# A change to a kernel

A Trainium2 kernel in raw Bass. Each change is traced through the code before it is run; then its result is given, and at the end why.

## The inputs

From the reference program:

~~~python
D_MODEL = 1024
BATCH = 1
SEQ = 256
DEPTH = 2
SSM_HEAD_DIM = 64
SSM_HEADS = D_MODEL // SSM_HEAD_DIM
SSM_WIDTH = SSM_HEADS * SSM_HEAD_DIM
SSM_GROUPS = 2
SSM_STATE = 128
SSM_CONV = 7
SSM_CHUNK = 128
ATTN_HEAD_DIM = 64
ATTN_HEADS = D_MODEL // ATTN_HEAD_DIM
ATTN_KV_HEADS = ATTN_HEADS // 4
ATTN_WIDTH = ATTN_HEADS * ATTN_HEAD_DIM
KV_WIDTH = ATTN_KV_HEADS * ATTN_HEAD_DIM
WINDOW = 128
ATTN_BLOCK = 128
KEY_SPAN = ATTN_BLOCK + 2 * WINDOW
REL_BUCKETS = 32
REL_MAX_DIST = 128
MIX_WIDTH = SSM_WIDTH + ATTN_WIDTH
D_FF = 256 * ((8 * D_MODEL // 3 + 255) // 256)
FFN_CONV = 3
NORM_EPS = 1e-6
BC_WIDTH = SSM_GROUPS * SSM_STATE
CONV_CH = SSM_WIDTH + 2 * BC_WIDTH
Z_END = SSM_WIDTH
XBC_END = Z_END + CONV_CH
DT_END = XBC_END + 2 * SSM_HEADS
Q_END = DT_END + ATTN_WIDTH
K_END = Q_END + KV_WIDTH
IN_COLS = K_END + KV_WIDTH
DEPTH_2 = 4
N_MIXERS = 4
N_CONV_LAYERS = (DEPTH_2 + 3) // 4
N_HGRN_LAYERS = (DEPTH_2 + 2) // 4
N_MLSTM_LAYERS = (DEPTH_2 + 1) // 4
def setup_inputs(seed=0):
    out = dict(first_inputs(seed))
    for name, value in second_inputs(seed + 1).items():
        if name != "x":
            out[name + "_2"] = value
    return out
def setup_inputs(seed=0):
    import zlib
    import numpy as np
    out = dict(_drawn_inputs(seed))
    spreads = {}
    factors = {'conv_b': 3.465,
     'attn_sink': 8.0,
     'ffn_conv_b': 7.838,
     'ffn_conv_b_2': 6.284,
     'cc_b_pw1_2': 8.0,
     'cc_dw_b_2': 7.736,
     'cc_ln_g_2': 5.485,
     'cc_ln_b_2': 8.0,
     'cc_b_pw2_2': 3.581,
     'hg_lb_logits_2': 8.0,
     'hg_norm_g_2': 8.0,
     'ml_conv_b_2': 8.0,
     'ml_w_gates_2': 6.057,
     'ml_norm_g_2': 7.621,
     'ml_skip_2': 8.0}
    for name, (base, spread) in spreads.items():
        noise = np.random.default_rng([zlib.crc32(name.encode()), seed]).standard_normal(out[name].shape)
        drawn = base * np.exp(spread * noise) if base else spread * noise
        out[name] = jnp.asarray(drawn.astype(out[name].dtype))
    for name, factor in factors.items():
        out[name] = (out[name] * factor).astype(out[name].dtype)
    return out
~~~

## The kernel

This version passes the check below. Parts that the changes do not touch are left out, as marked.

~~~python
import itertools
from contextlib import ExitStack
import numpy as np
import concourse.bass as bass
from concourse import mybir
F32 = mybir.dt.float32
I32 = mybir.dt.int32
ALU = mybir.AluOpType
ACT = mybir.ActivationFunctionType
AX = mybir.AxisListType.X
P = 128
T = 256
NT = T // P
D = 1024
KD = D // P
# ... lines 16 to 27 left out
DFF = 2816
FT = DFF // P
L1, L2 = 2, 4
# ... lines 31 to 50 left out
RING = 5
# ... lines 52 to 54 left out
ADA_COLS = 6 * D // P
ADA_UNITS = 6 * D // UC
FAST_FROM = 2
FAST_GATES = False
FORM_SLOTS = 4
# ... lines 60 to 90 left out
class Signals:
    def __init__(self, sem):
# ... lines 93 to 108 left out
        self.unit_used = sem("unit_used")
# ... lines 110 to 223 left out
        self.form_first = sem("form_first")
        self.form_third = sem("form_third")
        self.form_last = sem("form_last")
        self.tform_ready = sem("tform_ready")
        self.mid_ready = sem("mid_ready")
        self.mid_read = sem("mid_read")
        self.corner_read = sem("corner_read")
def weight_plan(a):
    phases, units, jobs = {}, [0], [0]
    def job(phase, sources):
        made = []
        for src, kt in sources:
# ... lines 236 to 252 left out
    for l in range(L1):
# ... lines 254 to 271 left out
        made = [[] for _ in parts]
# ... lines 273 to 324 left out
def build(nc, a, out):
    with ExitStack() as ctx:
        def sb(name, shape, dt=F32):
            return ctx.enter_context(nc.sbuf_tensor("sb_" + name, [P] + shape, dt))
        def sem(name):
            return ctx.enter_context(nc.semaphore(name))
# ... lines 331 to 368 left out
        ada = sb("ada", [L2, ADA_COLS])
        lb = sb("lb", [2, KD])
        lnp = sb("lnp", [2, 4, KD])
        bmean = sb("bmean", [2 * L2])
# ... lines 373 to 377 left out
        small = sb("small", [256])
# ... lines 379 to 393 left out
        L = [ctx.enter_context(nc.psum_tensor(f"job_bank{i}", [P, 512], F32)) for i in range(4)]
        M = [ctx.enter_context(nc.psum_tensor(f"mix_bank{i}", [P, 512], F32)) for i in range(4)]
        s = Signals(sem)
        unit_in = [sem(f"unit_in{i}") for i in range(RING)]
        ada_in = [sem(f"ada_in{i}") for i in range(ADA_RING)]
        bank_read = [sem(f"bank_read{i}") for i in range(4)]
# ... lines 400 to 419 left out
        first_w = small[:, 128:128 + KD]
# ... lines 421 to 423 left out
        ms_tok = small[:, 80:80 + NT]
        rs_tok = small[:, 84:84 + NT]
# ... lines 426 to 435 left out
        mx = small[:, 0:48].rearrange("p (v b e j) -> p v b e j", b=2, e=2, j=NT)
        ffn = Place(keep.at)
        fact = ffn(FT, T)
# ... lines 439 to 444 left out
        wforms = arena[:, 0:FORM_SLOTS * FORMS * half_k * P]\
            .rearrange("p (s f k c) -> p s f k c", f=FORMS, k=half_k, c=P)
        assert FORM_SLOTS * FORMS * half_k * P <= keep.at
        hform = t2[:, :, :].rearrange("p k t -> p (k t)").rearrange("p (f k c) -> p f k c", f=4, c=P)
        wide = ada_w.rearrange("p u k c -> p (u k c)")
        fform = [wide[:, 4 * P * 4 * i:4 * P * (4 * i + kt // 2)].rearrange("p (f k c) -> p f k c", f=4, c=P)
                 for i, kt in enumerate((8, 8, 6))]
# ... lines 452 to 458 stand in the diff
        assert cc.at <= keep.at
        cc = Place(keep.at)
        cc_gate = cc(KD, T)
        cc_u = cc(KD, CC_U)
        cc_v = cc(KD, T)
        cc_u4 = cc(CC_PE_TILES, 4, CC_U4)
        hg = Place(0)
# ... lines 466 to 472 left out
        hms = small[:, 96:112]
# ... lines 474 to 476 left out
        lbe = hg(L2, KD)
        lbs = small[:, 160:160 + 4 * KD].rearrange("p (l k) -> p l k", k=KD)
# ... lines 479 to 492 left out
        ml_ct = small[:, 64:64 + NT * ML_HEADS].rearrange("p (j h) -> p j h", h=ML_HEADS)
        sbk = Place(0)
        sb_q, sb_k, sb_v, sb_o = sbk(KD, T), sbk(KD, T), sbk(NT, D), sbk(KD, T)
        sb_z, sb_ee, sb_sp = ([sbk(2, 3, P) for _ in range(2)] for _ in range(3))
        sb_a = [sbk(2, 3, P) for _ in range(PAIRS)]
        fin_g, fin_b = fin_rows[:, 0:D], fin_rows[:, D:2 * D]
        fin_v = small[:, 128:160].rearrange("p (v j) -> p v j", j=NT)
        def fin_bank(k, j):
            b = [L[job[0] % 4] for job in glu_jobs(2, L2 - 1)[2]]
# ... lines 502 to 506 left out
        PC = {n: PAR0[n] for n, _ in PAR_ROWS}
        def pcol(name, at):
            return par[:, PC[name] + at:PC[name] + at + 1]
        def slot(unit):
            return ring[:, unit % RING, :, :]
        landed, got, units = {}, [0] * RING, []
        for _, made in jobs:
            for unit, src, kt in made:
                units.append((unit, src, kt))
        for unit, src, kt in sorted(units, key=lambda u: u[0]):
            got[unit % RING] += 16 * len(pieces(slot(unit), src))
            landed[unit] = got[unit % RING]
        def pair(bank):
            return bank[:, :].rearrange("p (t n) -> p t n", t=2)
        def quad(bank):
            return bank[:, :].rearrange("p (t n) -> p t n", t=4)
        def done_units(job):
            return job[1][-1][0] + 1
        def read_out(eng, job):
            eng.wait_ge(bank_read[job[0] % 4], job[0] // 4 + 1)
        def glu_jobs(stack, l):
            up = plan[((f"glu{stack}", l), "up")]
            return up[0::2], up[1::2], plan[((f"glu{stack}", l), "down")]
# ... lines 530 to 536 stand in the diff
        def form_slot(unit):
            return wforms[:, form_no[unit] % FORM_SLOTS, :, :, :]
        def form_free(eng, unit):
            if form_no[unit] >= FORM_SLOTS:
                eng.wait_ge(s.unit_used, fast_units[form_no[unit] - FORM_SLOTS][0] + 1)
        def tform_no(l, u=None):
            return 3 * (4 * (l - FAST_FROM) + (0 if u is None else u + 1))
        def corners(unit, kt):
            w, n = slot(unit), kt // 2
            return w[:, 0:n, 0:P], w[:, n:kt, 0:P], w[:, 0:n, P:UC], w[:, n:kt, P:UC]
        def products(eng, stack, l, i):
            if stack == 1:
                read_out(eng, glu_jobs(1, l)[1][i])
            else:
                eng.wait_ge(s.act_ready, FT // 2 * l + i + 1)
# ... lines 552 to 571 left out
        def _(sp):
# ... lines 573 to 588 left out
            held = plan["pw1"][-1][1][-1][0] + RING
            for unit, src, kt in sorted(units, key=lambda u: u[0]):
                if unit == held:
# ... lines 592 to 600 left out
                if unit >= RING:
                    sp.wait_ge(s.unit_used, unit - RING + 1)
                for dst, part in pieces(slot(unit)[:, 0:kt, 0:width(src)], src):
                    sp.dma_start(dst, part).then_inc(unit_in[unit % RING], 16)
# ... lines 605 to 611 left out
        def _(pool):
            count = [0]
            def step(ins):
                count[0] += 1
                ins.then_inc(s.pool_step, 1)
                pool.wait_ge(s.pool_step, count[0])
# ... lines 618 to 719 left out
                    src = bass.AP(dw_dram.tensor, r * KD, [[row, 32], [32 * row, 4], [1, CC_W4]])
                    pool.dma_start(cc_w4[32 * r:32 * r + 32, :, :], src).then_inc(s.dw4_in, 16)
            def tap_weights():
                pool.wait_ge(s.dw4_in, 64)
                for n in range(CC_PE_TILES):
                    m = CC_DVE_TILES + n
                    taps = cc_w4[:, :, m:m + 4 * (CC_ROUNDS - 1) * KD + 1:4 * KD].rearrange("p g j -> p j g")
# ... lines 727 to 738 stand in the diff
                    ssd_rows(layer)
                pool.wait_ge(s.tail_x, 2 * layer + 1)
                if layer == L2 - 1:
                    gate_loads()
                if layer == L1 - 1:
                    tap_loads()
                for c in range(ADA_UNITS):
                    if layer == L1 - 1 and c == 8:
                        tap_weights()
                    if layer == L2 - 1 and c == 8:
# ... lines 749 to 761 left out
                                             blk_mask[:, :].unsqueeze(2).to_broadcast([P, P // BLK, BLK]), ALU.mult)
                ins.then_inc(s.bd_ready, 1)
            pool.wait_ge(s.rows_ready, L1 + 1)
            pool.dma_start(ml_dram.rearrange("h (r t) -> h r t", t=T), ml_row[0:ML_HEADS, 5:7, :])\
                .then_inc(s.row_out, 16)
            pool.wait_ge(s.row_out, 16 * (L1 + 1))
            for b in range(2):
# ... lines 769 to 780 stand in the diff
            def parts(job, rhs, ready=None, tokens=False):
                j, made = job
                bank = pair(L[j % 4])
                if j >= 4:
                    pe.wait_ge(bank_read[j % 4], j // 4)
                k0, kn = 0, sum(kt for _, _, kt in made)
                for unit, src, kt in made:
                    pe.wait_ge(unit_in[unit % RING], landed[unit])
                    w = slot(unit)
                    n = width(src)
                    for t in range(1 if n < UC else 2):
                        for k in range(kt):
# ... lines 793 to 801 left out
                            mm = pe.matmul(o, st, mv, start=(k0 + k == 0 and t == 0), stop=(k0 + k == kn - 1),
                                           skip_group_check=True)
                            if k == kt - 1 and t == (0 if n < UC else 1):
                                mm.then_inc(s.unit_used, 1)
                            yield
                    k0 += kt
            def fill(stream, n=None):
                for _ in itertools.islice(stream, n):
# ... lines 810 to 827 left out
            def half_steps(job, rhs, half, ready=None, bank=None, hooks={}):
                j, made = job
                if half == 0 and j >= 4:
                    pe.wait_ge(bank_read[j % 4], j // 4)
                o = pair(L[j % 4] if bank is None else bank)
                c = slice(half * P, (half + 1) * P)
                k0, kn = 0, sum(kt for _, _, kt in made)
                issued = 0
                for unit, _, kt in made:
                    if half == 0:
                        pe.wait_ge(unit_in[unit % RING], landed[unit])
                    w = slot(unit)
                    order = itertools.product(range(kt), range(2)) if ready else\
                        ((k, t) for t in range(2) for k in range(kt))
                    for k, t in order:
                        if ready and t == 0:
                            ready(k0 + k)
                        mm = pe.matmul(o[:, t, c], w[:, k, t * P:(t + 1) * P], rhs(k0 + k)[:, c],
                                       start=(k0 + k == 0 and t == 0 and (half == 0 or bank is not None)),
                                       stop=(k0 + k == kn - 1), skip_group_check=True)
# ... lines 848 to 850 left out
                        if half and issued == 2 * (k0 + kt):
                            mm.then_inc(s.unit_used, 1)
# ... lines 853 to 858 left out
            def quarter(o, st, mv, first=False):
                n = mv.shape[1]
                for k in range(n):
                    mm = pe.matmul(o, st[:, k, :], mv[:, k, :], start=(first and k == 0), stop=(k == n - 1),
                                   skip_group_check=True)
                return mm
            def first_products(job, u, rows, forms, n_t):
                j, made = job
                unit, _, kt = made[u]
                bank, f = quad(L[j % 4]), form_no[unit]
                if u == 0 and j >= 4:
                    pe.wait_ge(bank_read[j % 4], j // 4)
                pe.wait_ge(unit_in[unit % RING], landed[unit])
                a11, _, a21, _ = corners(unit, kt)
                quarter(bank[:, 3, :], a11, rows[:, 0:kt // 2, 0:P], u == 0)
                pe.wait_ge(s.form_first, f + 1)
                pe.wait_ge(s.tform_ready, n_t + 1)
                quarter(bank[:, 1, :], form_slot(unit)[:, 0, 0:kt // 2, :], forms[:, 0, :, :])
                pe.wait_ge(s.form_third, f + 1)
                pe.wait_ge(s.tform_ready, n_t + 2)
                mm = quarter(bank[:, 2, :], a21, forms[:, 2, :, :])
                if u == len(made) - 1:
                    mm.then_inc(s.mid_ready, 1)
            def cross_products(job, u, rows):
                unit, _, kt = job[1][u]
                _, a12, _, _ = corners(unit, kt)
                quarter(quad(L[job[0] % 4])[:, 0, :], a12, rows[:, kt // 2:kt, 0:P])
            def last_products(job, u, rows, forms, n_t, cross=True):
                unit, _, kt = job[1][u]
                bank = quad(L[job[0] % 4])
                _, _, _, a22 = corners(unit, kt)
                if u == 0:
                    pe.wait_ge(s.mid_read, fast_no[job[0]] + 1)
                if cross:
                    cross_products(job, u, rows)
                pe.wait_ge(s.form_last, form_no[unit] + 1)
                pe.wait_ge(s.tform_ready, n_t + 3)
                sums = form_slot(unit)
                quarter(bank[:, 3, :], sums[:, 1, 0:kt // 2, :], forms[:, 1, :, :])
                quarter(bank[:, 1, :], sums[:, 2, 0:kt // 2, :], rows[:, kt // 2:kt, P:T])
                quarter(bank[:, 2, :], a22, forms[:, 3, :, :]).then_inc(s.unit_used, 1)
            def x_sums(half):
                c = slice(half * P, (half + 1) * P)
                pe.wait_ge(s.acc_ready, due(s.acc_ready))
                pe.matmul(M[half][:, 0:P], ones[:, :], t1[:, 2, c], start=True, stop=True, skip_group_check=True)
            def square_sums(norm, half):
# ... lines 905 to 907 left out
                pe.matmul(M[half][:, at:at + P], ones[:, :], t1[:, 0, c], start=(norm != "mean"), stop=True,
                          skip_group_check=True).then_inc(s.stat_ready, 1)
            def whole_sums(half):
# ... lines 911 to 915 left out
                pe.matmul(M[1][:, c], pick[:, 0, :], part, start=(half == 0), stop=True, skip_group_check=True)
                pe.matmul(M[1][:, T + half * P:T + (half + 1) * P], pick[:, 1, :], part, start=False, stop=True,
                          skip_group_check=True).then_inc(s.stat_ready, 1)
# ... lines 919 to 957 left out
            def last_tail(jobs_, rhs):
# ... lines 959 to 964 left out
                pe.wait_ge(s.tail_x, 2 * L1 + 2 * L2)
                turn_final((6, 7), (1,)).then_inc(s.fin_turned, 1)
            def fast_glu(l, before, ns):
                gates, values, downs = glu_jobs(2, l)
# ... lines 969 to 971 left out
                held = None
                for job in ups[2:]:
                    if job[0] in fast_no:
                        first_products(job, 0, *over_h)
                        if held:
                            last_products(held, 0, *over_h)
                        held = job
# ... lines 979 to 981 left out
                    if held:
                        last_products(held, 0, *over_h)
                        held = None
                    fill(stream)
                def over_f(u):
                    return fact[:, 8 * u:min(8 * u + 8, FT), :], fform[u], tform_no(l, u)
# ... lines 988 to 1008 stand in the diff
                for u in range(3):
                    last_products(d1, u, *over_f(u))
                last = l == L2 - 1
                if last:
                    read_out(pe, d0)
                    turn_final((0, 1), range(NT))
                first_products(d2, 1, *over_f(1))
                first_products(d2, 2, *over_f(2))
                def row_of(k):
                    return fact[:, k, :]
                tail = half_steps(d3, row_of, 0)
                fill(tail, 2 * KD)
                for u in range(3):
                    last_products(d2, u, *over_f(u))
                if last:
                    read_out(pe, d1)
# ... lines 1025 to 1028 left out
                if last:
                    last_tail(downs, row_of)
                else:
                    tail_rest(downs, row_of, "mean")
            def glu(stack, l, before, ns):
                gates, values, downs = glu_jobs(stack, l)
                if stack == 2 and l >= FAST_FROM:
# ... lines 1036 to 1057 left out
                project(downs, lambda k: fact[:, k, :], act_first, kind, 1, conditioning if cond else None)
# ... lines 1059 to 1063 left out
            pe.transpose(L[1][:, 0:L1 * KD], rows[0:L1 * KD, 0, :], ident[0:L1 * KD, 0:L1 * KD]).then_inc(s.x_turned, 1)
# ... lines 1065 to 1070 left out
            for j in range(NT):
                pe.wait_ge(s.rstd_tok, 2 + j)
                mm = pe.matmul(L[2][:, j * P:(j + 1) * P], ones[:, :], rs_diag[:, j, :], start=True, stop=True)
            mm.then_inc(s.x_turned, 1)
            pe.wait_ge(s.early_rows_in, 16 * (EARLY_LOADS - 1))
            for b in range(EARLY_BATCHES):
                mm = turn_rows(b, L[3], b)
# ... lines 1078 to 1087 left out
            def first_sums():
# ... lines 1089 to 1093 left out
                pe.matmul(M[2][:, 0:2 * L2 * KD], ones[:, :],
                          par[:, PC["post_ln_b_2"]:PC["post_ln_b_2"] + 2 * L2 * KD],
                          start=True, stop=True).then_inc(s.rel_turned, 1)
            for l in range(L1):
# ... lines 1098 to 1107 left out
                else:
                    xbc_jobs = plan[("xbc", l)]
                    heads(xbc_jobs[:4] + plan[("dt", l)] + xbc_jobs[4:], "square", glu_jobs(1, l - 1)[2], 1)
# ... lines 1111 to 1155 left out
                def gated_stats(g):
                    j = out1[g][0]
                    pe.wait_ge(bank_read[j % 4], j // 4)
# ... lines 1159 to 1188 left out
                def attn_out(p):
# ... lines 1190 to 1192 left out
                    else:
                        pe.wait_ge(bank_read[out1[-1][0] % 4], out1[-1][0] // 4)
                    for kt in range(NT):
                        for e in range(2):
                            g = p // 4 * 2 + e
                            mm = pe.matmul(out_bank[e * HD:(e + 1) * HD, 0:T], v1[:, kt, g * HD:(g + 1) * HD],
                                           ptbuf[:, p % 2, e, kt, :], start=(kt == 0), stop=(kt == NT - 1),
                                           skip_group_check=True)
# ... lines 1201 to 1203 left out
                def mixed_part(i, u):
                    j, made = out1[i]
                    bank = pair(L[j % 4])
                    unit = made[u][0]
                    if u == 0:
                        pe.wait_ge(bank_read[j % 4], j // 4)
                        if i < GROUPS:
                            pe.wait_ge(s.gstd_ready, GROUPS * l + i + 1)
                    pe.wait_ge(unit_in[unit % RING], landed[unit])
                    for t in range(2):
                        for k in range(KD):
# ... lines 1215 to 1219 left out
                            mm = pe.matmul(bank[:, t, :], slot(unit)[:, k, t * P:(t + 1) * P], mixed(u * KD + k),
                                           start=(u == 0 and k == 0 and t == 0), stop=(u == 1 and k == KD - 1),
                                           skip_group_check=True)
                            if k == KD - 1 and t == 1:
                                mm.then_inc(s.unit_used, 1)
# ... lines 1225 to 1413 left out
            def mixed_pair(n):
# ... lines 1415 to 1437 left out
                if n == 0:
                    pe.matmul(M[3][:, 0:T], zero_row[:, 0:P], ml_xc[:, 0, :], start=True, stop=False,
                              skip_group_check=True)
# ... lines 1441 to 1472 left out
            def ml_values(i):
# ... lines 1474 to 1479 left out
                pe.matmul(M[1][:, 0:T], ones[:, :], ml_s[:, i % 2, 0, :], start=True, stop=False,
                          skip_group_check=True)
                pe.matmul(M[1][:, P:T], ones[:, :], ml_s[:, i % 2, 1, P:T], start=False, stop=True,
                          skip_group_check=True)
                for k in range(4):
                    o = pair(M[2 + k // 2])[:, k % 2, :]
                    c0 = (4 * i + k) * P
                    pe.matmul(o, ml_v[:, 0, c0:c0 + P], ml_s[:, i % 2, 0, :], start=(k % 2 == 0), stop=False,
                              skip_group_check=True)
                    mm = pe.matmul(o[:, P:T], ml_v[:, 1, c0:c0 + P], ml_s[:, i % 2, 1, P:T], start=False, stop=True,
                                   skip_group_check=True)
# ... lines 1491 to 1530 left out
            def later_sums(g):
# ... lines 1532 to 1534 left out
                for e in range(2):
                    bank, sp_ = quad(M[2 + e]), sb_sp[g % 2][:, e, :, :]
                    pe.matmul(bank[:, 0:2, :], from_s[:, :], sp_[:, 0:2, :], start=True, stop=False,
                              skip_group_check=True)
                    pe.matmul(bank[:, 1, :], ones[:, :], sp_[:, 2, :], start=False, stop=True, skip_group_check=True)
                    mm = pe.matmul(bank[:, 2, :], from_s[:, :], sp_[:, 2, :], start=False, stop=True,
                                   skip_group_check=True)
                mm.then_inc(s.la_ready, 1)
            def stick_out(g):
# ... lines 1544 to 1550 left out
                for e in range(2):
                    hd = slice((2 * g + e) * HD, (2 * g + e + 1) * HD)
                    pe.matmul(o[e][:, 0:T].rearrange("p (t n) -> p t n", t=2), sb_v[:, 0, hd], sb_a[g][:, e, 0:2, :],
                              start=True, stop=False, skip_group_check=True)
                for e in range(2):
                    hd = slice((2 * g + e) * HD, (2 * g + e + 1) * HD)
                    mm = pe.matmul(o[e][:, P:T], sb_v[:, 1, hd], sb_a[g][:, e, 2, :], start=False, stop=True,
                                   skip_group_check=True)
# ... lines 1559 to 1561 left out
            heads(sb_first[:3], "mean", glu_jobs(2, 2)[2], 1)
# ... lines 1563 to 1581 left out
        def _(act):
            due = Due()
            count = [0]
            def step(ins):
                count[0] += 1
                ins.then_inc(s.act_step, 1)
            def settle():
                act.wait_ge(s.act_step, count[0])
            def out_of(job, dst, func=ACT.Copy):
                act.wait_ge(s.unit_used, done_units(job))
                act.activation(dst, pair(L[job[0] % 4]), func).then_inc(bank_read[job[0] % 4], 1)
# ... lines 1593 to 1625 left out
            def keep_mid(job):
                n = fast_no[job[0]]
                act.wait_ge(s.mid_ready, n + 1)
                if n >= 2:
                    read_out(act, fast_jobs[n - 2])
                act.activation(parts_kept[:, n % 2, 0:3 * P], L[job[0] % 4][:, P:4 * P], ACT.Copy).then_inc(s.mid_read, 1)
            def keep_corner(job):
                act.wait_ge(s.unit_used, done_units(job))
                act.activation(parts_kept[:, fast_no[job[0]] % 2, 3 * P:4 * P], L[job[0] % 4][:, 3 * P:4 * P], ACT.Copy)\
                   .then_inc(s.corner_read, 1)
            def fast_glu(l):
                gates, values, downs = glu_jobs(2, l)
# ... lines 1638 to 1641 left out
                held = None
                act.wait_ge(s.pads_ready, due(s.pads_ready))
                for i, (g, u) in enumerate(zip(gates, values)):
                    for at, job in ((0, g), (2, u)):
                        if job[0] in fast_no:
                            keep_mid(job)
                            if held:
                                keep_corner(held)
                            if at == 0 and i > 1:
                                pass
                            held = job
                            continue
                        if held:
                            keep_corner(held)
                            held = None
                        if at == 0 and i >= 2:
                            products(act, 2, l, i - 2)
# ... lines 1659 to 1671 stand in the diff
                keep_mid(d2)
                squares(1)
                keep_corner(d2)
                squares(2)
            def early_square(jobs_, i):
                read_out(act, jobs_[i])
                square_pair(i, slice(0, T))
# ... lines 1679 to 1691 left out
            def glu(stack, l):
                gates, values, downs = glu_jobs(stack, l)
# ... lines 1694 to 1707 left out
                gate(FT // 2 - 1)
# ... lines 1709 to 1718 left out
            act.activation(first_w, L[1][:, 0:KD], ACT.Copy).then_inc(s.x_ready, 1)
            for b in range(4):
                act.wait_ge(s.x_turned, 2 + b)
                act.activation(x[:, 2 * b:2 * b + 2, :], pair(M[b]), ACT.Copy).then_inc(s.x_ready, 1)
            act.wait_ge(s.par_turned, 1)
            act.activation(par[:, 0:EARLY_BATCHES * P], L[3][:, 0:EARLY_BATCHES * P], ACT.Copy).then_inc(s.par_cols, 1)
# ... lines 1725 to 1730 left out
            for l in range(L1):
                if l:
                    rms(glu_jobs(1, l - 1)[2], 1)
# ... lines 1734 to 1762 left out
                for g in range(GROUPS):
                    act.wait_ge(s.cb_ready, GROUPS * l + g + 1)
                    step(act.activation(cbw[:, g, :, :], pair(M[2 + g]), ACT.Copy))
# ... lines 1766 to 1778 left out
                def keep_q(i):
                    job = plan[("q", l)][i]
                    act.wait_ge(s.unit_used, done_units(job))
                    act.activation(q1[:, 2 * i:2 * i + 2, :], pair(L[job[0] % 4]), ACT.Copy, scale=float(HD) ** -0.5)\
                       .then_inc(bank_read[job[0] % 4], 1)
# ... lines 1784 to 1845 left out
            for i in range(KD // 2):
                gj = plan["pw1"][2 * i]
                act.wait_ge(s.unit_used, done_units(gj))
# ... lines 1849 to 1851 left out
                ins.then_inc(bank_read[gj[0] % 4], 1)
# ... lines 1853 to 1909 left out
            for b in range(4):
                act.wait_ge(s.kd_turned, b + 1)
                act.activation(hkt[:, :, b * 2 * P:(b + 1) * 2 * P], pair(M[b]), ACT.Copy).then_inc(s.kd_read, 1)
# ... lines 1913 to 1936 left out
            def keep_pair(n):
                m = 2 * n
                for i, dst in enumerate((ml_v[:, :, m * P:(m + 2) * P], ml_qk[:, :, m, :], ml_qk[:, :, m + 1, :])):
                    act.wait_ge(s.mq_ready, 3 * n + i + 1)
                    act.activation(dst, pair(M[i]), ACT.Copy).then_inc(s.mq_read, 1)
# ... lines 1942 to 1962 left out
            for b in range(2):
                act.wait_ge(s.mdm_ready, b + 1)
                for i in (2 * b, 2 * b + 1):
                    d0, d1, floor = ml_stab[:, i, 0, :], ml_d1[:, i, :], ml_stab[:, i, 1, :]
# ... lines 1967 to 1970 left out
            def keep_head(i):
# ... lines 1972 to 1977 left out
                act.activation(ml_q[:, 4 * i + 2:4 * i + 4, :], pair(M[3]), ACT.Copy).then_inc(s.mn_read, 1)
# ... lines 1979 to 2037 left out
            def final_keep(ks, j):
                bank, _ = fin_bank(ks[0], j)
# ... lines 2040 to 2064 left out
        def _(vec):
            due = Due()
            count = [0]
            def step(ins):
                count[0] += 1
                ins.then_inc(s.vec_step, 1)
            def settle():
                vec.wait_ge(s.vec_step, count[0])
# ... lines 2073 to 2126 left out
            def gate_col(l, which, k):
                at = (3 * which + 2) * KD + k
                return ada[:, l, at:at + 1]
            def gated_to_x(job, i, l, which):
                vec.wait_ge(s.unit_used, done_units(job))
                for t in range(2):
# ... lines 2133 to 2136 left out
                    if t:
                        ins.then_inc(bank_read[job[0] % 4], 1)
# ... lines 2139 to 2151 left out
            def tail_done(job, half):
                if half == 0:
                    vec.wait_ge(s.half_done, due(s.half_done))
                else:
                    vec.wait_ge(s.unit_used, done_units(job))
            def gated_tail(jobs_, ns, half, l, which, ms=None):
                c = slice(half * P, (half + 1) * P)
                for n, job in enumerate(jobs_[-ns:]):
# ... lines 2160 to 2163 left out
                    for t in range(2):
# ... lines 2165 to 2167 left out
                        if t and half == 0:
                            ins.then_inc(bank_read[job[0] % 4], 1)
# ... lines 2170 to 2173 left out
            def centre_half(half, v, sum_x, sum_sq):
# ... lines 2175 to 2181 left out
                vec.scalar_tensor_tensor(out=rstd[:, hi], in0=sum_sq, scalar=1.0 / D, in1=red[:, hi],
                                         op0=ALU.mult, op1=ALU.subtract).then_inc(s.var_ready, 1)
# ... lines 2184 to 2273 left out
            def add_to_x(job, i):
                vec.wait_ge(s.unit_used, done_units(job))
                vec.tensor_tensor(x[:, 2 * i:2 * i + 2, :], x[:, 2 * i:2 * i + 2, :], pair(L[job[0] % 4]), ALU.add)\
                   .then_inc(bank_read[job[0] % 4], 1)
            def add_tail(jobs_, ns, half):
                c = slice(half * P, (half + 1) * P)
                for n, job in enumerate(jobs_[-ns:]):
# ... lines 2281 to 2284 left out
                    if half == 0:
                        ins.then_inc(bank_read[job[0] % 4], 1)
# ... lines 2287 to 2334 left out
            def ada_finish(l):
                vec.wait_ge(s.ada_turned, ada_n[0] // ADA_UNITS)
                b = PC["ada_b_2"] + l * ADA_COLS
                for t in range(2):
                    turned = M[3][:, UC + t * P:UC + (t + 1) * P].rearrange("p (j r) -> p r j", j=4)
                    step(vec.tensor_tensor(ada[:, l, :].rearrange("p (r j t) -> p t r j", j=4, t=2)[:, t, :, :],
# ... lines 2341 to 2344 left out
                for c in (KD, 4 * KD):
                    step(vec.tensor_scalar(ada[:, l, c:c + 2 * KD], ada[:, l, c:c + 2 * KD], 1.0, None, ALU.add))
# ... lines 2347 to 2349 left out
            def first_columns():
                step(vec.tensor_scalar(lnp[:, 1, 0, :], ada[:, 0, KD:2 * KD], 1.0 / ALPHA, None, ALU.mult))
                step(vec.tensor_copy(lnp[:, 1, 1, :], ada[:, 0, 0:KD]))
                step(vec.tensor_scalar(lnp[:, 1, 2, :], pcols("final_norm_w", 0), ALPHA, None, ALU.mult))
                step(vec.tensor_tensor(lnp[:, 1, 3, :], pcols("cc_b_pw2_2", 0), ada[:, 0, 2 * KD:3 * KD], ALU.mult))
                settle()
            def glu(stack, l):
                gates, values, downs = glu_jobs(stack, l)
                cond = stack == 1 or l < 2
                wname, bname = ("ffn_conv_w", "ffn_conv_b") if stack == 1 else ("ffn_conv_w_2", "ffn_conv_b_2")
                width = FT if stack == 1 else 2 * FT
# ... lines 2361 to 2366 left out
                def chain(i, q):
                    c = 2 * i + q % 2 + (FT if q >= 2 else 0)
# ... lines 2369 to 2371 left out
                for i, (g, u) in enumerate(zip(gates, values)):
# ... lines 2373 to 2380 left out
                    if stack == 1:
                        vec.wait_ge(s.unit_used, done_units(u))
                        vec.tensor_tensor(fact[:, 2 * i:2 * i + 2, :], fcv[:, i % 2, 0:2, :], pair(L[u[0] % 4]),
                                          ALU.mult).then_inc(bank_read[u[0] % 4], 1)
                    else:
                        vec.tensor_tensor(fact[:, 2 * i:2 * i + 2, :], fcv[:, i % 2, 0:2, :], fcv[:, i % 2, 2:4, :],
# ... lines 2387 to 2389 left out
                if stack == 2 and l < L2 - 1:
                    norm_columns(2 * l + 1)
                for i, job in enumerate(downs[:-1]):
# ... lines 2393 to 2398 left out
                    else:
                        gated_to_x(job, i, l, 1)
                        if l < L2 - 1:
                            gather(job, i)
                if stack == 1 and l == 0:
                    rms_tail(downs, 1, pcols("norm1_w", KD), h, s.h_ready)
                    due(s.h_ready, 2 * KD)
                elif stack == 1:
                    first_columns()
                    rms_tail(downs, 1, lnp[:, 1, 2, :], x, s.xc_ready)
                    due(s.xc_ready, 2 * KD)
                elif l < L2 - 1:
                    post_norm(downs, 1, 2 * l + 1)
                else:
                    final_norm(downs)
                if cond:
                    ada_finish(l if stack == 1 else l + 2)
                if stack == 2 and l < L2 - 1:
                    rescale_x(2 * l + 1)
            def branch_out(name, ns, n):
# ... lines 2419 to 2422 left out
                post_norm(plan[name], ns, n)
                if n // 2 < FAST_FROM:
                    rescale_x(n)
            def weight_forms(unit, kt):
                a11, a12, a21, a22 = corners(unit, kt)
                f = [form_slot(unit)[:, i, 0:kt // 2, :] for i in range(FORMS)]
                vec.wait_ge(unit_in[unit % RING], landed[unit])
# ... lines 2430 to 2449 stand in the diff
                vec.wait_ge(s.mid_read, n + 1)
                step(vec.tensor_tensor(v[:, 4 * P:5 * P], v[:, 0:P], v[:, P:2 * P], ALU.add))
                vec.wait_ge(s.corner_read, n + 1)
                settle()
                return v[:, 2 * P:4 * P], v[:, 3 * P:5 * P], L[job[0] % 4]
# ... lines 2455 to 2467 stand in the diff
                step(vec.scalar_tensor_tensor(out=x0, in0=bank[:, 0:T], scalar=g0, in1=x0, op0=ALU.mult, op1=ALU.add))
                vec.scalar_tensor_tensor(out=x1, in0=bank[:, T:2 * T], scalar=g1, in1=x1, op0=ALU.mult, op1=ALU.add)\
# ... lines 2470 to 2476 stand in the diff
                def chain(i, q):
                    c = 2 * i + q % 2 + (FT if q >= 2 else 0)
                    return (fcv[:, i % 2, q, :], [fraw[:, i % 2, q, j:j + T] for j in range(FFN_TAPS)],
                            [pcol("ffn_conv_w_2", (l * FFN_TAPS + j) * 2 * FT + c) for j in range(FFN_TAPS)],
                            pcol("ffn_conv_b_2", l * 2 * FT + c))
                vec.memset(fraw[:, :, :, 0:2], 0.0).then_inc(s.pads_ready, 1)
                own(s.pads_ready, due(s.pads_ready))
                more_forms(1)
                vec.wait_ge(s.h_ready, due(s.h_ready, 0) + 2 * KD)
                row_forms(h[:, :, :], hform)
# ... lines 2487 to 2493 stand in the diff
                            join_tiles(job, *(fraw[:, i % 2, q + t, FFN_TAPS - 1:FFN_TAPS - 1 + T] for t in range(2)))
                        read_out(vec, job)
                        convolve([chain(i, q), chain(i, q + 1)], [None, s.gconv_ready] if q == 0 else None)
                        if q == 0:
                            due(s.gconv_ready)
                            more_forms(1)
                        elif FAST_GATES:
                            more_forms(1)
                    settle()
# ... lines 2503 to 2508 stand in the diff
                        row_forms(fact[:, k0:min(k0 + 8, FT), :], fform[i // 4])
# ... lines 2510 to 2516 stand in the diff
                if l < L2 - 1:
                    post_norm(downs, 1, 2 * l + 1)
                    rescale_x(2 * l + 1)
                else:
                    final_norm(downs)
            vec.wait_ge(s.x_in[1], 16)
            vec.tensor_tensor_reduce(out=t1[:, 4:8, :].rearrange("p k t -> p (k t)"), in0=x_tok[:, 1, :],
# ... lines 2524 to 2532 left out
            def first_h():
                vec.wait_ge(s.x_turned, 6)
                step(vec.tensor_copy(rstd[:, 0:T], L[2][:, 0:T]))
# ... lines 2536 to 2540 left out
            def first_rel():
# ... lines 2542 to 2547 left out
                vec.tensor_reduce(bmean[:, :], M[2][:, 0:2 * L2 * KD].rearrange("p (n k) -> p n k", k=KD), AX, ALU.add)\
# ... lines 2549 to 2551 left out
            lbm, lbt = small[:, 200:200 + KD], small[:, 210:210 + KD]
            def bound_logits():
                logits = par[:, PC["hg_lb_logits_2"]:PC["hg_lb_logits_2"] + L2 * KD].rearrange("p (l k) -> p l k", k=KD)
# ... lines 2555 to 2557 left out
                vec.tensor_tensor(lbs, logits, lbm.unsqueeze(1).to_broadcast([P, L2, KD]), ALU.subtract)\
                   .then_inc(s.lb_ready, 1)
            def bounds():
# ... lines 2561 to 2565 left out
                step(vec.tensor_tensor(lbs, lbs, lbt.unsqueeze(1).to_broadcast([P, L2, KD]), ALU.mult))
# ... lines 2567 to 2569 left out
                step(vec.tensor_tensor(lb[:, 0, :], lb[:, 0, :], lbs[:, 0, :], ALU.subtract))
# ... lines 2571 to 2575 left out
            for l in range(L1):
# ... lines 2577 to 2583 left out
                def rates():
# ... lines 2585 to 2587 left out
                    vec.wait_ge(s.unit_used, done_units(job))
                    vec.tensor_scalar(srow[0:32, 0, :], L[job[0] % 4][0:32, 0:T], dtb[0:32, l:l + 1], None, ALU.add)\
                       .then_inc(bank_read[job[0] % 4], 1)
# ... lines 2591 to 2787 left out
            def keep_u(i):
                gj, aj = plan["pw1"][2 * i:2 * i + 2]
                read_out(vec, gj)
                vec.wait_ge(s.unit_used, done_units(aj))
# ... lines 2792 to 2798 left out
                ins.then_inc(bank_read[aj[0] % 4], 1)
# ... lines 2800 to 2847 left out
            vec.tensor_tensor(chunks(he), chunks(hb), chunks(hb)[:, :, mid:mid + 1].to_broadcast(shape),
                              ALU.subtract).then_inc(s.b_ready, 1)
            vec.tensor_tensor(chunks(t2[:, :, :]), chunks(hb)[:, :, HG_CHUNK - 1:].to_broadcast(shape), chunks(hb),
                              ALU.subtract).then_inc(s.b_ready, 1)
# ... lines 2852 to 3082 left out
~~~

## The check

Each version is built for the chip and then run in the instruction-level simulator with its race detector on. The run must end, and the outputs must be finite and agree with the reference within bounds. A version can fail by a data race, a semaphore race, a deadlock, NaN or inf, wrong values, a read of memory that it has not written, or a refusal by the build. The simulator fills memory that was never written with NaN and refuses most reads of bytes that still belong to an earlier tile. The race detector takes semaphore waits and drains, with what follows from them, as order. Queue order serves between TensorE's matmuls and transposes, except in the row-tile case below; on another engine it does not order a compute instruction's write after an earlier compute instruction's read, whatever the distance. It also counts as data races, when nothing orders them, two engines on one PSUM bank and 32-partition quadrant, reads included; two matmuls from different row tiles of one tiling mode into one bank and quadrant; and two Pool instructions in which different Q7 cores both read or both write the same 16 partitions, the cores being counted from each operand's start partition. A wait on an engine's compute instruction covers its earlier compute instructions. Most reads of SBUF or PSUM bytes last written under another tensor's name are refused, padding included.

## Change 1, to the kernel above

~~~diff
--- before.py
+++ after.py
@@ -452,7 +452,6 @@
         fin_at = k1_at
         fin_rows = arena[:, fin_at:fin_at + 2 * D]
         parts_kept = arena[:, fin_at + 2 * D:fin_at + 2 * D + 2 * 5 * P].rearrange("p (b c) -> p b c", b=2)
-        ngate = small[:, 224:224 + KD]
         cc = Place(0)
         cc_w4 = cc(4, CC_W4)
         cc_st = cc(CC_PE_TILES, CC_ROUNDS * 4 * 32).rearrange("p n (j g c) -> p n j g c", g=4, c=32)
@@ -530,7 +529,10 @@
         def fast_up(l):
             gates, values, _ = glu_jobs(2, l)
             return [job for both in zip(gates[1:], values[1:]) for job in (both if FAST_GATES else both[1:])]
-        fast_jobs = [job for l in range(FAST_FROM, L2) for job in fast_up(l) + glu_jobs(2, l)[2][:-1]]
+        def fast_down(l):
+            d0, d1, d2, _ = glu_jobs(2, l)[2]
+            return [(d0[0], d0[1][:2]), d1, d2]
+        fast_jobs = [job for l in range(FAST_FROM, L2) for job in fast_up(l) + fast_down(l)]
         fast_no = {job[0]: n for n, job in enumerate(fast_jobs)}
         fast_units = [made for job in fast_jobs for made in job[1]]
         form_no = {unit: n for n, (unit, _, _) in enumerate(fast_units)}
@@ -727,12 +729,6 @@
                     shape = [P, CC_ROUNDS, 4, 32]
                     pool.tensor_tensor(cc_st[:, n, :, :, :], mask32[:, :].unsqueeze(1).unsqueeze(1).to_broadcast(shape),
                                        taps.unsqueeze(3).to_broadcast(shape), ALU.mult).then_inc(s.dw4_made, 1)
-            def third_forms(l):
-                for job in fast_up(l) + glu_jobs(2, l)[2][:-1]:
-                    for unit, _, kt in job[1]:
-                        a11, _, a21, _ = corners(unit, kt)
-                        pool.wait_ge(s.form_first, form_no[unit] + 1)
-                        pool.tensor_tensor(a21, a21, a11, ALU.add).then_inc(s.form_third, 1)
             n = 0
             for layer in range(L2):
                 if layer < L1:
@@ -769,12 +765,10 @@
                 src = bass.AP(ml_dram.tensor, b * 4 * T, [[0, P], [1, 4 * T]])
                 pool.dma_start(ml_stab[:, 2 * b:2 * b + 2, :, :].rearrange("p h r t -> p (h r t)"), src)\
                     .then_inc(s.quad_in[b], 16)
-            third_forms(2)
             pool.wait_ge(s.tail_x, 11)
             for dst, name in ((fin_g, "post_ln_g_2"), (fin_b, "post_ln_b_2")):
                 row = a[name].rearrange("a b c -> (a b) c")[2 * L2 - 1:2 * L2, :]
                 pool.dma_start(dst, row.to_broadcast([P, D])).then_inc(s.fin_in, 16)
-            third_forms(3)
         @block.tensor
         def _(pe):
             due = Due()
@@ -988,21 +982,30 @@
                 def made_to(pair):
                     products(pe, 2, l, pair)
                 d0, d1, d2, d3 = downs
+                d0_fast = fast_down(l)[0]
                 made_to(1)
-                first_products(d0, 0, *over_f(0))
+                first_products(d0_fast, 0, *over_f(0))
+                made_to(5)
+                first_products(d0_fast, 1, *over_f(1))
                 if held:
                     last_products(held, 0, *over_h)
-                made_to(5)
-                first_products(d0, 1, *over_f(1))
                 made_to(7)
-                cross_products(d0, 0, over_f(0)[0])
-                cross_products(d0, 1, over_f(1)[0])
-                made_to(9)
-                first_products(d0, 2, *over_f(2))
+                pe.wait_ge(s.mid_read, fast_no[d0[0]] + 1)
+                cross_products(d0_fast, 0, over_f(0)[0])
+                cross_products(d0_fast, 1, over_f(1)[0])
+                for u in range(2):
+                    last_products(d0_fast, u, *over_f(u), cross=False)
                 first_products(d1, 0, *over_f(0))
-                made_to(10)
-                for u in range(3):
-                    last_products(d0, u, *over_f(u), cross=(u == 2))
+                pe.wait_ge(s.corner_read, fast_no[d0[0]] + 1)
+                unit, _, kt = d0[1][2]
+                pe.wait_ge(unit_in[unit % RING], landed[unit])
+                for k in range(kt):
+                    if k % 2 == 0:
+                        made_to(8 + k // 2)
+                    for t in range(2):
+                        mm = pe.matmul(pair(L[d0[0] % 4])[:, t, :], slot(unit)[:, k, t * P:(t + 1) * P],
+                                       fact[:, 16 + k, :], start=False, stop=(k == kt - 1), skip_group_check=True)
+                mm.then_inc(s.unit_used, 1)
                 first_products(d1, 1, *over_f(1))
                 first_products(d1, 2, *over_f(2))
                 first_products(d2, 0, *over_f(0))
@@ -1659,13 +1662,13 @@
                         out_of(job, fraw[:, i % 2, at:at + 2, off:off + T])
                     if i:
                         gate(i - 1)
-                if held:
-                    keep_corner(held)
                 gate(FT // 2 - 1)
                 d0, d1, d2, _ = downs
                 squares = (lambda n: None) if l == L2 - 1 else (lambda n: early_square(downs, n))
-                keep_mid(d0)
-                keep_corner(d0)
+                d0_fast = fast_down(l)[0]
+                keep_mid(d0_fast)
+                keep_corner(held)
+                keep_corner(d0_fast)
                 keep_mid(d1)
                 squares(0)
                 keep_corner(d1)
@@ -2430,20 +2433,19 @@
                 form_free(vec, unit)
                 vec.tensor_tensor(f[0], a21, a22, ALU.add).then_inc(s.form_first, 1)
                 own(s.form_first, form_no[unit] + 1)
-                step(vec.tensor_tensor(f[1], f[0], a11, ALU.add))
-                settle()
-                vec.tensor_tensor(f[2], f[1], a12, ALU.add).then_inc(s.form_last, 1)
+                vec.tensor_tensor(a21, a11, a21, ALU.subtract).then_inc(s.form_third, 1)
+                step(vec.tensor_tensor(f[1], f[0], a11, ALU.subtract))
+                settle()
+                vec.tensor_tensor(f[2], a12, f[1], ALU.subtract).then_inc(s.form_last, 1)
             def row_forms(rows, forms):
                 n = rows.shape[1] // 2
                 b11, b12, b21, b22 = rows[:, 0:n, 0:P], rows[:, 0:n, P:T], rows[:, n:, 0:P], rows[:, n:, P:T]
-                vec.tensor_tensor(forms[:, 0, :, :], b11, b12, ALU.subtract).then_inc(s.tform_ready, 1)
+                vec.tensor_tensor(forms[:, 0, :, :], b12, b11, ALU.subtract).then_inc(s.tform_ready, 1)
                 vec.tensor_tensor(forms[:, 2, :, :], b22, b12, ALU.subtract).then_inc(s.tform_ready, 1)
                 own(s.tform_ready, due(s.tform_ready, 3) - 1)
-                step(vec.scalar_tensor_tensor(out=forms[:, 1, :, :], in0=forms[:, 0, :, :], scalar=-1.0, in1=b22,
-                                              op0=ALU.mult, op1=ALU.subtract))
-                settle()
-                vec.scalar_tensor_tensor(out=forms[:, 3, :, :], in0=forms[:, 1, :, :], scalar=-1.0, in1=b21,
-                                         op0=ALU.mult, op1=ALU.subtract).then_inc(s.tform_ready, 1)
+                step(vec.tensor_tensor(forms[:, 1, :, :], b22, forms[:, 0, :, :], ALU.subtract))
+                settle()
+                vec.tensor_tensor(forms[:, 3, :, :], b21, forms[:, 1, :, :], ALU.subtract).then_inc(s.tform_ready, 1)
             def add_mid(job):
                 n = fast_no[job[0]]
                 v = parts_kept[:, n % 2, :]
@@ -2455,13 +2457,12 @@
             def join_tiles(job, first, second):
                 upper, lower, bank = add_mid(job)
                 step(vec.tensor_tensor(first, bank[:, 0:T], upper, ALU.add))
-                vec.scalar_tensor_tensor(out=second, in0=bank[:, T:2 * T], scalar=-1.0, in1=lower, op0=ALU.mult,
-                                         op1=ALU.subtract).then_inc(bank_read[job[0] % 4], 1)
+                vec.tensor_tensor(second, bank[:, T:2 * T], lower, ALU.add).then_inc(bank_read[job[0] % 4], 1)
                 settle()
             def join_to_x(job, i, l):
                 upper, lower, bank = add_mid(job)
                 x0, x1 = x[:, 2 * i, :], x[:, 2 * i + 1, :]
-                g0, g1 = gate_col(l, 1, 2 * i), ngate[:, 2 * i + 1:2 * i + 2]
+                g0, g1 = gate_col(l, 1, 2 * i), gate_col(l, 1, 2 * i + 1)
                 step(vec.scalar_tensor_tensor(out=x0, in0=upper, scalar=g0, in1=x0, op0=ALU.mult, op1=ALU.add))
                 step(vec.scalar_tensor_tensor(out=x1, in0=lower, scalar=g1, in1=x1, op0=ALU.mult, op1=ALU.add))
                 settle()
@@ -2470,7 +2471,7 @@
                    .then_inc(bank_read[job[0] % 4], 1)
             def fast_glu(l, n):
                 gates, values, downs = glu_jobs(2, l)
-                todo = iter([made for job in fast_up(l) + downs[:-1] for made in job[1]])
+                todo = iter([made for job in fast_up(l) + fast_down(l) for made in job[1]])
                 def more_forms(count):
                     for unit, _, kt in itertools.islice(todo, count):
                         weight_forms(unit, kt)
@@ -2487,7 +2488,6 @@
                 if FAST_GATES:
                     more_forms(1)
                 rescale_x(n)
-                step(vec.tensor_scalar(ngate, ada[:, l, 5 * KD:6 * KD], -1.0, None, ALU.mult))
                 for i, (g, u) in enumerate(zip(gates, values)):
                     for q, job in ((0, g), (2, u)):
                         if job[0] in fast_no:
@@ -2503,6 +2503,8 @@
                     vec.wait_ge(s.sg_ready, due(s.sg_ready))
                     vec.tensor_tensor(fact[:, 2 * i:2 * i + 2, :], fcv[:, i % 2, 0:2, :], fcv[:, i % 2, 2:4, :],
                                       ALU.mult).then_inc(s.act_ready, 1)
+                    if i == FT // 2 - 1:
+                        more_forms(1)
                     if i in (3, 7, 10):
                         own(s.act_ready, FT // 2 * l + i + 1)
                         k0 = 8 * (i // 4)
@@ -2510,7 +2512,8 @@
                 if l < L2 - 1:
                     norm_columns(2 * l + 1)
                 for i, job in enumerate(downs[:-1]):
-                    more_forms(3 if i else FORM_SLOTS)
+                    more_forms((3, 2, 0)[i])
+                    vec.wait_ge(s.unit_used, done_units(job))
                     join_to_x(job, i, l)
                     if l < L2 - 1:
                         gather(job, i)
~~~

### Trace

1. Hunks in order.
- `ngate` is dropped from `small`.
- `fast_down` gives `(d0[0], d0[1][:2]), d1, d2`. `fast_jobs`, `fast_units` and `form_no` follow, so there are 18 forms a layer, not 19.
- Pool loses `third_forms` and both calls.
- PE down section: d0 uses two fast units. Its third unit becomes plain matmuls after `corner_read`, and `last_products(held)` moves later.
- ACT: `keep_corner(held)` moves behind `keep_mid(d0_fast)`.
- DVE: `weight_forms` makes `a21` and increments `form_third`. Signs change there and in `row_forms`.
- `join_tiles` and `join_to_x` add the lower half. `g1` is `gate_col`.
- `todo`, the `ngate` write, `more_forms` counts and a new `unit_used` wait change.

2. Algebra. `corners` gives A11 = w[first k, 0:P], A12 = w[second k, 0:P], A21 and A22 in columns P:UC. The new forms are f0 = A21+A22, a21 := A11−A21, f1 = f0−A11, f2 = A12−f1. The row forms are F0 = B12−B11, F2 = B22−B12, F1 = B22−F0, F3 = B21−F1.
Quads after both phases:
- q0 = A12·B21
- q1 = f0·F0 + f2·B22
- q2 = (A11−A21)·F2 + A22·F3
- q3 = A11·B11 + f1·F1

These are Winograd's products, with P4 negated through F3. The mid copy holds v = [P5, P7, P1], the corner adds U2 = P1+P6, and `add_mid` makes P5+P7.
- first = [q0+P1, q1+U2] = [C11, P5+P3+U2 = C12].
- second = [q2+U2, q3+P5+P7] = [P7−P4+U2 = C21, C22].

All signs are plus, as `join_tiles` now has them, and `join_to_x` adds with positive gates. `gate_col(l, 1, 2*i+1)` reads column 5·KD+2i+1, the column `ngate` used to negate. The values agree.

3. Does the plain third unit fit this bank? Its result goes to `pair(...)[:, t, :]`: tile 0 on q0 and q1, tile 1 on q2 and q3, tokens in order. The join adds the kept parts to the bank, so plain products add straight into C11..C22, provided the corner copy of q3 precedes them. `pe.wait_ge(s.corner_read, fast_no[d0[0]] + 1)` stands in front. `start=False` needs set bits: q3 was started, q1 and q2 written in the first phase, q0 by `cross_products`. All are set, so the matmuls accumulate. `fact[:, 16 + k, :]` for k = 0..5 covers 16..21 (FT = 22). `made_to(8 + k // 2)` waits pairs 8, 9, 10. This unit is not in `todo`, so its `a21` stays raw. Correct.

4. DVE hazards in `weight_forms`. f0 reads a21, and a21 is then overwritten; `own(s.form_first, form_no[unit] + 1)` lies between. The in-place subtraction has equal offsets. f1 reads f0 after the same own; f2 reads f1 after `settle()`. PE waits `form_third` f+1 before it reads a21, and increments come in form order from one engine. SP overwrites the slot after `unit_used`, whose matmul waited on `form_last`, covering the earlier DVE work. In `row_forms`, `due(..., 3) - 1` covers the first two increments, and `settle` stands before F3. All operands are SBUF except one PSUM input in the joins, which is legal for VectorE.

5. Form counts, local numbers: values 1..10 are forms 0..9, d0 has 10, 11, d1 has 12..14, d2 has 15..17. DVE makes 1 at the start, 11 in the i loop (0..11), one at i = 10 (form 12), then 3 (13..15), 2 (16, 17), 0. The sum is 18, equal to `todo`.

6. Can the ring or form slots lock? Let u10 be unit U: d0 = U+1..U+3, d1 = U+4..U+6, d2 = U+7..U+9. SP loads unit n once `unit_used` reaches n−4.
- PE `first_products(d0_fast, 1)` needs form 11, made at i = 10, q = 0, before DVE joins u10. It frees on form 7, long used.
- Form 12 frees on u9, and form 13 on u10.
- Form 14 needs d0u0 used and U+6 loaded (count U+2). Form 15 needs d0u1 used and U+7 loaded (count U+3). Both come from `last_products(d0_fast)`, which needs only forms 10 and 11.
- PE's `first_products(d1, 0)` needs form 12, already made before DVE reaches 13.
- Forms 16 and 17 need d1u0 and d1u1 used. PE's d1 last phase needs forms 12..14, and the preceding d2u0 first phase form 15: all made earlier. U+8 and U+9 need counts U+4 and U+5, met by d0u2 and d1u0.

`unit_used` still rises in unit order: U, U+1, U+2, U+3 plain, then d1. No cycle here.

7. Does ACT's new order lock? After loop i = 10 ACT runs `gate(10)`, which can follow DVE's gate convolution; that follows `out_of` for g10, already issued. `keep_mid(d0_fast)` is number 10 and waits `mid_ready` 11, plus `read_out(act, fast_jobs[8])`, u9, joined at i = 9; u9's corner was kept at ACT's g10 step. PE reaches that mid through form 11, the tforms of i = 7 and `made_to(5)`, none needing u10's corner. `keep_corner(held)` then waits U+1, given by PE's last phase, which needs u10's mid, already kept. DVE's u10 join follows. `corner_read` counts stay in order: u10 as 10, d0 as 11. The later `keep_mid(d1)` waits u10's join and `keep_mid(d2)` d0's; both joins precede any dependence on them. `squares(0)` waits d0's join, which needs the plain unit, and for that PE needs nothing of ACT later than d0's corner. Closed.

8. PSUM overlap in bank d0. ACT reads q1..q3 in the mid copy while PE works in bank u10; PE's explicit `pe.wait_ge(s.mid_read, ...)` precedes `cross_products`. ACT's corner read waits `done_units(d0_fast)` = U+3; PE touches only bank d1 until `corner_read`. DVE reads bank d0 only after `vec.wait_ge(s.unit_used, done_units(job))` with the full job, U+4; `corner_read` alone would have let it overlap the plain matmuls. `parts_kept` slot 0 held u9 before d0, released by u9's join; slot 1 stays with u10 until d1's mid.

9. Row operands and tforms. d0u0's first phase reads rows 0..3 after pair 1; d0u1 reads 8..11 after pair 5; the second halves follow pair 7. Each phase also waits its tform. h and `hform` are read later by the moved held phase, but DVE leaves the up loop only after u10's join, so printed DVE writers cannot pass it.

10. Pool removal. The `fin_g` and `fin_b` loads are still behind `tail_x` 11, which lies past layer 2's glu, so the missing calls release nothing earlier in effect. Every `form_third` wait has its DVE increment. Other uses of `ngate` in left-out lines cannot be seen; the printed ones are all gone.

11. Weighing: signs, counts, slots and order all hold. The riskiest access is the plain third unit written into d0's bank between the corner copy and the join. It is closed on one side by the `corner_read` wait and on the other by the new full-job `unit_used` wait. The forecast is a pass, with left-out tails as the remaining doubt.

Verdict before the run: it passes the check (chance of passing: 89 in 100).

### Result

The version passed the check. It also gave the right result on a Trainium2 chip.

## Why change 1 passed

A near version failed with a data race:

~~~text
PsumBankConflict: PSUM bank conflict (core 0): Activation READ(job_bank0) and the earlier PE WRITE(job_bank0) both use PSUM bank 0, partitions 0-31, and nothing orders them: the earlier instruction is PE instruction #6291 and engine Activation is only synchronized with PE instructions through #6283.
Prior Instruction I-8728 :  PE Matmult out=[dt.float32@job_bank0_set:[[512, 128], [1, 128]]] in=[dt.float32@sb_arena_set+9984:[[27130, 128], [1, 128]], dt.float32@sb_ring_set+1792:[[10240, 128], [1, 128]]] start_tensor_calc=False stop_tensor_calc=True tile_size=(128, 128) tile_position=(0, 0) 
[cut]
~~~

From that version to this one:

~~~diff
--- before.py
+++ after.py
@@ -986,9 +986,10 @@
                 made_to(1)
                 first_products(d0_fast, 0, *over_f(0))
+                made_to(5)
+                first_products(d0_fast, 1, *over_f(1))
                 if held:
                     last_products(held, 0, *over_h)
-                made_to(5)
-                first_products(d0_fast, 1, *over_f(1))
                 made_to(7)
+                pe.wait_ge(s.mid_read, fast_no[d0[0]] + 1)
                 cross_products(d0_fast, 0, over_f(0)[0])
                 cross_products(d0_fast, 1, over_f(1)[0])
@@ -1662,6 +1663,4 @@
                     if i:
                         gate(i - 1)
-                if held:
-                    keep_corner(held)
                 gate(FT // 2 - 1)
                 d0, d1, d2, _ = downs
@@ -1669,4 +1668,5 @@
                 d0_fast = fast_down(l)[0]
                 keep_mid(d0_fast)
+                keep_corner(held)
                 keep_corner(d0_fast)
                 keep_mid(d1)
~~~

The weak point is d0's bank between its first phase and its mid copy. With d0 reduced to two fast units, `mid_ready` fires in `first_products(d0_fast, 1, ...)`, before `cross_products` writes quarter 0 of the bank from which `keep_mid(d0_fast)` reads quarters 1 to 3. Different columns do not help: the PSUM skill page makes bank and quadrant the unit. In the passing kernel before the change, the cross products stood before `first_products(d0, 2, ...)`, so ACT's `mid_ready` wait covered them.

This version holds through `pe.wait_ge(s.mid_read, fast_no[d0[0]] + 1)` ahead of the cross products. The near version lacked it. Its message names a PE write to `job_bank0` at offset 0, with ring operand +1792 = 7·256, the k = 7, columns 0:P matmul that ends a cross product. The ACT reader is likely `keep_mid(d0_fast)`. ACT was ordered through #6283 and the write is #6291: eight later, likely the two cross products of four matmuls each.

The other moves in hunks 1 to 3 only shift u10's last phase and corner copy; whether the wait alone would pass is not run. Later accesses are closed by PE's `corner_read` wait and DVE's full-job `unit_used` wait.

The trace in hindsight. The forecast was right. Step 8 decided it: it put ACT's mid copy against the cross products in d0's bank and closed the pair with the explicit `mid_read` wait, the line the near version lacked. The recount agrees: 10 + 2 + 3 + 3 = 18 forms, mid number 10 waiting for 11, unit counts U+3 and U+4. The summary in step 11 ranked the plain third unit highest and left out the mid-copy hazard, although step 8 had closed it. Step 10 placed `tail_x` 11 on left-out increments, and its `ngate` doubt about left-out lines is settled by the pass; step 7's order of joins and copies is borne out too.

To carry over. When fewer units feed an early "ready" increment, check every write to that PSUM bank that now falls after the increment: where it shares a 32-partition quadrant with the read, it must be ordered against the reader, by a wait on the reader's completion or by letting the reader wait for an increment that covers the write, even if it touches other columns of the bank.
